# A change to a kernel

A Trainium2 kernel in raw Bass. Each change is traced through the code before it is run; then its result is given, and at the end why.

## The inputs

From the reference program:

~~~python
D_MODEL = 1024
BATCH = 1
SEQ = 256
DEPTH = 2
GRID_W = 64
HEAD_DIM = 128
ATTN_WIDTH = D_MODEL
N_HEADS = ATTN_WIDTH // HEAD_DIM
N_KV_HEADS = 2
GROUP = N_HEADS // N_KV_HEADS
KV_WIDTH = N_KV_HEADS * HEAD_DIM
Q_BLOCK = 128
ROPE_THETA = 10000.0
ROPE_HALF = HEAD_DIM // 2
POOL_WINDOWS = (2, 4, 8, 16)
N_POOL_GROUPS = 4
POOL_WIDTH = D_MODEL // 2
POOL_GROUP_DIM = POOL_WIDTH // N_POOL_GROUPS
IN_COLS = ATTN_WIDTH + 2 * KV_WIDTH + POOL_WIDTH + 2 * D_MODEL
N_PEER_HEADS = 8
PEER_QUERY_DIM = 512
SUBKEY_DIM = PEER_QUERY_DIM // 2
N_KEYS = 128
N_EXPERTS = N_KEYS * N_KEYS
PEER_TOPK = 16
TOKEN_BLOCK = 128
N_ADA = 6
EPS = 1e-6
CTX_LEN = 256
N_HEADS_2 = 16
HEAD_DIM_2 = D_MODEL // N_HEADS_2
D_FF = 2816
N_MIXERS = 2
NA_KH_MAX = 8
NA_KW = 16
NA_QC = 16
NA_KBW = 2 * NA_KW
CONV_W = 3
ROPE_BASE = 10000.0
N_MOD = 9
N_NA_LAYERS = (DEPTH + N_MIXERS - 1) // N_MIXERS
N_CONV_LAYERS = DEPTH // N_MIXERS
DN_ALPHA = (2.0 * DEPTH) ** 0.25
LN_EPS = 1e-6
def setup_inputs(seed=0):
    out = dict(first_inputs(seed))
    for name, value in second_inputs(seed + 1).items():
        if name != "x":
            out[name + "_2"] = value
    return out
def setup_inputs(seed=0):
    import zlib
    import numpy as np
    out = dict(_drawn_inputs(seed))
    spreads = {}
    factors = {'ada_b': 3.935,
     'norm_mix_w': 3.745,
     'q_norm_w': 8.0,
     'k_norm_w': 8.0,
     'pool_scale': 4.09,
     'norm_ffn_w': 2.795,
     'ctx_2': 200.0,
     'ada_b_2': 4.44,
     'na_rpb_2': 64.0,
     'c_ctx_2': 8.0}
    for name, (base, spread) in spreads.items():
        noise = np.random.default_rng([zlib.crc32(name.encode()), seed]).standard_normal(out[name].shape)
        drawn = base * np.exp(spread * noise) if base else spread * noise
        out[name] = jnp.asarray(drawn.astype(out[name].dtype))
    for name, factor in factors.items():
        out[name] = (out[name] * factor).astype(out[name].dtype)
    return out
~~~

## The kernel

This version passes the check below. Parts that the changes do not touch are left out, as marked.

~~~python
from collections import namedtuple
import numpy as np
import concourse.bass as bass
from concourse import mybir
from concourse.alu_op_type import AluOpType as ALU
F32 = mybir.dt.float32
F32R = mybir.dt.float32r
U32 = mybir.dt.uint32
ACT = mybir.ActivationFunctionType
AX = mybir.AxisListType
P = 128
D = 1024
KT = D // P
T = 256
# ... lines 15 to 25 left out
HEADS2, HEAD_DIM2 = 16, 64
# ... lines 27 to 175 left out
def build(nc, ctx, stream, columns, tables, x_in, ctx_in, rpb, c_rows, h_spill, c_spill, out):
# ... lines 177 to 228 left out
    banks = [ctx.enter_context(nc.psum_tensor(f"bank{i}", [P, 512], F32)) for i in range(8)]
# ... lines 230 to 302 left out
    xh_ready = sem("xh_ready")
# ... lines 304 to 327 left out
    pv_done = sem("pv_done")
# ... lines 329 to 447 left out
    def _(pool):
# ... lines 449 to 497 left out
        for qb in range(TT):
            for r2 in range(2):
                row = 2 * qb + r2
                dst = arena[64 * r2:64 * r2 + 64, BIAS + qb * HEADS2 * T:BIAS + (qb + 1) * HEADS2 * T]
                pool.dma_start(dst.rearrange("p (h r) -> p h r", h=HEADS2),
# ... lines 503 to 513 left out
    def _(act):
# ... lines 515 to 639 left out
        def token_root(bank, func, dst, updates=0):
# ... lines 641 to 832 left out
        before = DEPTH * HEADS
# ... lines 834 to 847 left out
        for n in range(HEADS2):
# ... lines 849 to 854 left out
            if n + 2 < HEADS2:
# ... lines 856 to 885 left out
    def _(dve):
# ... lines 887 to 1479 left out
            add_bias(0, 2, 16, 24, sides=2)
            residual_factor(0, 0, 1, 0.5)
        hooks[15] = context_gate
        pairs(stages["ffn.0.0"], 2, ffn_combine, hooks, then=stages["ffn.0.0.x"], opened=True)
        dve.wait_ge(view_ready, 1)
        def context_sum():
            stream_sum(factor_of_sum, ctx_tiles, evacuated)
        factor_of_sum = lambda k: scale[:, k:k + 1]
        def context_inverse():
            invert(rms)
            add_bias(0, 2, 24, 40, sides=2)
            operand_coefficients(0, 24, 1, "ln_g.0.0", "ln_b.0.0")
        def context_normed():
            step(tt_op(ctx_tiles, ctx_tiles, spread(rms, KT), MUL))
            settle()
        hooks = {-1: context_sum, 0: lambda: centre(ctx_tiles), 5: context_inverse, 6: context_normed}
        hooks.update(pieces(8, ctx_tiles, None, shift, first_pair))
        pairs(stages["ffn.0.0.x"], 2, ffn_combine, hooks, then=stages["kv_ctx"])
        residual_factor(0, 0, 0, 0.5)
        st = stages["kv_ctx"]
        product(st, None, 0, 1)
        dve.wait_ge(view_ready, 1 + KT)
        stream_sum(factor_of_sum, X_, evacuated)
        product(st, None, 1, 3)
        operand_coefficients(0, 24, 0, "ln_g.0.0", "ln_b.0.0")
        stream_coefficients("ln_g.0.0", "ln_b.0.0")
        centre(X_)
        product(st, None, 3, 9)
        invert(rms)
        product(st, None, 9, 11)
        for n, piece in pieces(11, X_, rms, shift, second_pair).items():
            piece()
            product(st, None, n, n + 1, then=stages["qkv"])
        st = stages["qkv"]
        dve.wait_ge(bias_loaded, 16 * TT * 2)
        both = A(BIAS, TT * HEADS2 * T).rearrange("p (n c) -> p n c", c=GRID_W)
        eighth = TT * HEADS2 * ROWS // 8
        for n in range(8):
            part = both[:, n * eighth:(n + 1) * eighth, :]
            step(tt_op(part, part, spread(mask, eighth), ADD))
            product(st, None, n, n + 1)
        product(st, None, 8, 10)
        def rope2(at, cos, sin, c, n):
            x = tiles(at + 512 * c, 2)
            step(tt_op(tiles(TMP, 2), x, spread(cos, 2), MUL))
            settle()
            dve.wait_ge(swapped, seen("swapped"))
            tt_op(x, banks[c][:, :].rearrange("p (n w) -> p n w", w=T), spread(sin, 2), MUL).then_inc(turned_used, 1)
            dve.wait_ge(turned_used, 5 * DEPTH + n + 1)
            tt_op(x, x, tiles(TMP, 2), ADD).then_inc(roped, 1)
            dve.wait_ge(roped, 5 * DEPTH + n + 1)
        for c, (a, b) in enumerate(((10, 12), (12, 13), (13, 15), (15, 18))):
            rope2(QT, cos2_q, sin2_q, c, c)
            update_view((c,))
            product(st, None, a, b)
        for c, (a, b) in enumerate(((18, 20), (20, 21), (21, 23), (23, 24))):
            rope2(KTL, cos2, sin2, c, 4 + c)
            update_view((4 + c,))
            product(st, None, a, b, then=stages["na_o"])
        before = DEPTH * HEADS
        def maxes2(n):
            t, qb = divmod(n, 2)
            o = 8 * (n % 4)
            for i in range(2):
                bank = banks[4 * (n % 2) + i]
                dve.wait_ge(scores_ready, before + 2 * n + i + 1)
                step(tt_op(bank[:, 0:T], bank[:, 0:T], A(BIAS + (qb * HEADS2 + 2 * t + i) * T, T), ADD))
            for i in range(2):
                dve.wait_ge(dve_step, steps.n - 1)
                step(dve.reduce_max(small[:, o + i:o + i + 1], banks[4 * (n % 2) + i][:, :], AX.X))
            settle()
            dve.tensor_scalar(small[:, o + 2:o + 4], small[:, o:o + 2], -1.0, None, MUL).then_inc(negmax_ready, 1)
        def normalise2(n):
            o = 8 * (n % 4)
            dve.wait_ge(exp_done, 2 * before + 2 * n + 2)
            step(dve.reciprocal(small[:, o + 6:o + 8], small[:, o + 4:o + 6]))
            settle()
            for i in range(2):
                p = A(PR2 + (n % 2) * 1024 + i * 512, 512)
                dve.tensor_scalar(p, p, small[:, o + 6 + i:o + 7 + i], None, MUL).then_inc(probs_ready, 1)
        maxes2(0)
        maxes2(1)
        normalise2(0)
        for n in range(HEADS2):
            if n + 2 < HEADS2:
                maxes2(n + 2)
            if n + 1 < HEADS2:
                normalise2(n + 1)
            if n % 2 == 0 and n:
                rest_of_head(n // 2 - 1)
        rest_of_head(KT - 1)
        dve.wait_ge(view_ready, 1 + 2 * KT)
        add_bias(0, 2, 40, 48)
        add_bias(0, 2, 48, 72)
        residual_factor(0, 24, 0, 1.0)
        def coefficients(l, which, next_l, next_base):
            name = (f"ln_g.{l}.{which}", f"ln_b.{l}.{which}")
            operand_coefficients(next_l, next_base, 0, *name)
            stream_coefficients(*name)
        def layer_norm(then):
            centre(X_)
            lo(then, 1)
            invert(rms)
            operand(X_, modul, factor, shift, rms)
        def ffn(name, l, which, updates, then, after=None):
            def coefficients_after():
                if name == "ffn.1.1":
                    add_bias(1, 2, 64, 72)
                residual_factor(l, 0 if which == 0 else 48, 0, 0.5)
                if after is not None:
                    dve.wait_ge(view_ready, 1 + KT * updates)
                    add_bias(1, 2, *((0, 24) if after == (1, 0) else (24, 40)))
                    coefficients(l, which, *after)
            hooks = {n + 1: lambda n=n: update_view((2 * n, 2 * n + 1)) for n in range(4)}
            hooks[8] = coefficients_after
            pairs(stages[name], 2, ffn_combine, hooks, then=then, opened=True)
            dve.wait_ge(view_ready, 1 + KT * updates)
            stream_sum(factor_of_sum, X_, evacuated)
        coefficients(0, 1, 0, 48)
        product(stages["na_o"], residual(lambda k: scale[:, bass.ds(k, 1)]), then=stages["ffn.0.1"])
        layer_norm(stages["ffn.0.1"])
        ffn("ffn.0.1", 0, 2, 3, stages["ffn.1.0"], (1, 0))
        layer_norm(stages["ffn.1.0"])
        ffn("ffn.1.0", 1, 0, 4, stages["conv_in"], (1, 24))
        layer_norm(stages["conv_in"])
        st = stages["conv_in"]
        cu, conv = tiles(CU, KT, T + 2), tiles(CT, KT)
        b_gate, c_gate, hv = tiles(CONV, KT), tiles(CONV + 8 * T, KT), tiles(CONV + 16 * T, KT)
        product(st, None, 0, 3, opened=True)
        for k in range(KT):
            update_view((k,))
            product(st, None, 3 + k, 4 + k)
        product(st, None, 11, 12)
        step(dve.memset(A(CU, KT * (T + 2)), 0.0))
        settle()
        product(st, None, 12, 17)
        def convolve(k):
            dve.wait_ge(group_free, 2 + st.g + 16 + k + 1)
            step(tt_op(cu[:, k, 1:1 + T], c_gate[:, k, :], hv[:, k, :], MUL))
            settle()
            step(dve.tensor_scalar(conv[:, k, :], cu[:, k, 0:T], column("conv.0", k), None, MUL))
            for tap in (1, 2):
                settle()
                step(dve.scalar_tensor_tensor(conv[:, k, :], cu[:, k, tap:tap + T], column(f"conv.{tap}", k),
                                              conv[:, k, :], MUL, ADD))
            settle()
            tt_op(modul[:, k, :], conv[:, k, :], b_gate[:, k, :], MUL).then_inc(m_ready, 1)
        for k in range(KT - 1):
            product(st, None, 17 + k, 18 + k, then=stages["conv_o"])
            convolve(k)
        rest((0, 1, 2, 3, 4, 5), modul)
        convolve(KT - 1)
        rest((6, 7), modul)
        dve.wait_ge(view_ready, 1 + 5 * KT)
        add_bias(1, 2, 40, 64)
        residual_factor(1, 24, 0, 1.0)
        coefficients(1, 1, 1, 48)
        product(stages["conv_o"], residual(lambda k: scale[:, bass.ds(k, 1)]), then=stages["ffn.1.1"])
        layer_norm(stages["ffn.1.1"])
        ffn("ffn.1.1", 1, 2, 6, None)
        centre(X_)
        invert(rms)
        for k in range(KT):
            tt_op(X[:, k, :], X[:, k, :], rms, MUL).then_inc(centred, 1)
    @block.tensor
    def _(pe):
        seen = Seen()
        acts = [0]
        pe.sem_inc(halves_free, SLOTS)
        pe.sem_inc(onehots_free, 2)
        pe.sem_inc(group_free, 2)
# ... lines 1651 to 1815 left out
        def keep_busy(n, bank):
            for _ in range(n):
                pe.matmul(bank[:, 0:P], mean_d[:, :], mean_d[:, :], start=True, stop=True)
# ... lines 1819 to 1822 left out
        for l in range(DEPTH):
# ... lines 1824 to 1826 left out
            keep_busy(14 if l else 12, banks[0])
# ... lines 1828 to 1908 left out
            keep_busy(14, banks[7])
            product(stages[f"w_out.{l}"])
            mean_square(SQ, banks[6])
            keep_busy(14, banks[0])
# ... lines 1913 to 1972 left out
            turn_sum()
            column_mean(ctx_tiles, banks[6], evacuated, "evacuated")
        pairs(stages["ffn.0.0.x"], 2,
              {-1: context_mean,
               3: lambda: mean_square(ZSQ, banks[7])}, second_pair, sum_read)
        finish_acc()
        st = stages["kv_ctx"]
        product(st, 0, 1)
        turn_sum()
        product(st, 1, 3)
        column_mean(X_, banks[6], evacuated, "evacuated")
        product(st, 3, 8)
        mean_square(ZSQ, banks[7])
        product(st, 8, 16)
        def values(kts):
            for kt in kts:
                src = VT if kt < 2 else VTC
                for c in range(2):
                    if kt != 2:
                        pe.wait_ge(v_ready, 2 + 2 * ((kt + 2) % 4 - 1) + c + 1)
                    for f in range(4):
                        last = pe.transpose(banks[6 + c][:, f * P:(f + 1) * P],
                                            A(src + (4 * c + f) * T + (kt % 2) * P, P), ident[:, :])
                    last.then_inc(v_transposed, 1)
        def swap(at, c, n):
            if n >= 4:
                pe.wait_ge(turned_used, 5 * DEPTH + n - 3)
            pe.matmul(banks[c][:, :], swap2, A(at + 512 * c, 512), start=True, stop=True).then_inc(swapped, 1)
        product(stages["qkv"], 0, 4, second_pair)
        pe.wait_ge(rms_ready, 2 * DEPTH + 3)
        pe.wait_ge(centred, 2 * KT)
        pe.wait_ge(group_free, 2 + st.g + 16)
        values((2, 3))
        st = stages["qkv"]
        product(st, 4, 10, second_pair)
        pe.wait_ge(group_free, 2 + st.g + 8)
        for c in range(4):
            swap(QT, c, c)
        product(st, 10, 18, second_pair)
        pe.wait_ge(group_free, 2 + st.g + 16)
        for c in range(4):
            swap(KTL, c, 4 + c)
        product(st, 18, 24, second_pair)
        pe.wait_ge(group_free, 2 + st.g + 24)
        values((0, 1))
        before = DEPTH * HEADS
        def scores2(n):
            t, qb = divmod(n, 2)
            at = t * T
            for keys, k_at in enumerate((KTL, KTC)):
                for i in range(2):
                    part = slice(64 * i, 64 * i + 64)
                    if n >= 2 and keys == 0:
                        pe.wait_ge(exp_done, 2 * before + 2 * (n - 2) + i + 1)
                    last = pe.matmul(banks[4 * (n % 2) + i][:, keys * T:(keys + 1) * T],
                                     arena[part, QT + at + qb * P:QT + at + (qb + 1) * P],
                                     arena[part, k_at + at:k_at + at + T], start=True, stop=True)
                    if keys:
                        last.then_inc(scores_ready, 1)
        def turn_probs2(n):
            for i in range(2):
                pe.wait_ge(probs_ready, 2 * before + 2 * n + i + 1)
                if n:
                    pe.wait_ge(pt_copied, 2 * 8 + 2 * (n - 1) + i + 1)
                for kt in range(4):
                    last = pe.transpose(banks[2 + i][:, kt * P:(kt + 1) * P],
                                        A(PR2 + (n % 2) * 1024 + i * 512 + kt * P, P), ident[:, :])
                last.then_inc(transposed, 1)
        def values2(n):
            t, qb = divmod(n, 2)
            if qb == 0 and t >= 2:
                pe.wait_ge(xl_ready, made["na_o"] - KT + t - 1)
            for i in range(2):
                pe.wait_ge(pt_copied, 2 * 8 + 2 * n + i + 1)
            for kt in range(4):
                for i in range(2):
                    last = pe.matmul(banks[6 + t % 2][64 * i:64 * i + 64, qb * P:(qb + 1) * P],
                                     A(VNAT + kt * D + (2 * t + i) * HEAD_DIM2, HEAD_DIM2),
                                     A(PT2 + (n % 2) * 1024 + i * 512 + kt * P, P), start=kt == 0, stop=kt == 3)
            last.then_inc(pv_done, 1)
        pe.wait_ge(roped, 5 * DEPTH + 8)
        scores2(0)
        scores2(1)
        turn_probs2(0)
        pe.wait_ge(v_ready, 2 + 8)
        for n in range(HEADS2):
            if n + 2 < HEADS2:
                scores2(n + 2)
# ... lines 2061 to 2066 stand in the diff
            mean_square(ZSQ, banks[7])
            keep_busy(14, banks[0])
        seen.at["group_free"] = 2 + stages["na_o"].g
        stream_norm(group_free, "group_free")
        pairs(stages["ffn.0.1"], 2, opened=True)
        finish_acc()
        turn_sum()
        stream_norm(evacuated, "evacuated")
        pairs(stages["ffn.1.0"], 2, opened=True)
        finish_acc()
        turn_sum()
        stream_norm(evacuated, "evacuated")
        product(stages["conv_in"], opened=True)
        keep_busy(10, banks[0])
        product(stages["conv_o"])
        seen.at["group_free"] = 2 + stages["conv_o"].g
        stream_norm(group_free, "group_free")
        pairs(stages["ffn.1.1"], 2, opened=True)
        finish_acc()
        turn_sum()
        stream_norm(evacuated, "evacuated")
def shape_tables():
    at, n = table_places()
    out = np.zeros((P, n), np.float32)
    def put(name, value):
        a, w = at[name]
        out[:, a:a + w] = value
    put("ident", np.eye(P, dtype=np.float32))
    put("iota", np.arange(P, dtype=np.float32)[None])
    t = np.arange(T)
    row, col = (t // GRID_W).astype(np.float32), (t % GRID_W).astype(np.float32)
    def rope(prefix, head, inv):
        quarter = head // 4
        d = np.arange(P) % head
        half = d // (2 * quarter)
        freq = inv[d % quarter]
        ang = np.where(half[:, None] == 0, row[None], col[None]).astype(freq.dtype) * freq[:, None]
        second = (d // quarter) % 2
        put(f"cos{prefix}", np.cos(ang))
        put(f"sin{prefix}", np.sin(ang) * np.where(second == 1, 1.0, -1.0)[:, None].astype(ang.dtype))
        partner = np.arange(P) + np.where(second == 1, -quarter, quarter)
        swap = np.zeros((P, P), np.float32)
        swap[partner, np.arange(P)] = 1.0
        put(f"swap{prefix}", swap)
    inv1 = (1.0 / (np.float32(10000.0) ** (np.arange(0, 64, 2, dtype=np.float32) / np.float32(64)))).astype(np.float32)
    rope("1", HEAD_DIM, inv1)
    rope("2", HEAD_DIM2, 10000.0 ** (-np.arange(16) / 16))
    for name in ("cos2", "sin2"):
        a, w = at[name]
        put(name + "_q", out[:, a:a + w] * HEAD_DIM2 ** -0.5)
    counts = [np.clip(t + w // 2, 0, T) - np.clip(t - w // 2, 0, T) for w in POOL_WINDOWS]
    put("inv_count", np.concatenate([1.0 / c for c in counts])[None])
    qc, kc = np.arange(GRID_W)[:, None], np.arange(GRID_W)[None]
    first = np.clip(qc - NA_KW // 2, 0, GRID_W - NA_KW)
    ok = (kc >= first) & (kc < first + NA_KW)
    put("mask", np.tile(np.where(ok, 0.0, MASKED), (2, 1)))
    return out
def tile_units(w):
    n = w.shape[1] // P
    return w.reshape(KT, P, n, P).transpose(2, 1, 0, 3).reshape(n, P, UNIT)
def column_units(w):
    return w.reshape(D, -1, P).transpose(1, 2, 0)
def fill_stream(i):
    stages, _, _, _, _, fold_at, placed = plan()
    stream = np.empty((placed, P, UNIT), np.float32)
    def put(name, units):
        at = stages[name].source
        stream[at:at + len(units)] = units
    for l in range(DEPTH):
        put(f"w_in.{l}", tile_units(i["w_in"][l]))
        put(f"attn_o.{l}", tile_units(i["w_attn_o"][l]))
        mix = np.zeros((1, P, UNIT), np.float32)
        mix[0, :, :POOL_GROUPS * P] = i["pool_mix_w"][l].transpose(1, 0, 2).reshape(P, -1)
        put(f"pool_mix.{l}", mix)
        put(f"pool_o.{l}", i["w_pool_o"][l].reshape(POOL_GROUPS, P, UNIT))
        put(f"w_out.{l}", tile_units(i["w_out"][l]))
        put(f"query.{l}", tile_units(i["w_query"][l]))
        put(f"sub_keys.{l}", i["sub_keys"][l].reshape(4, 4, KEYS, 2, P).transpose(0, 4, 1, 3, 2).reshape(4, P, UNIT))
        put(f"expert_u.{l}", i["expert_u"][l].reshape(KEYS, KEYS, KT, P).transpose(1, 3, 2, 0).reshape(KEYS, P, UNIT))
        put(f"expert_v.{l}", i["expert_v"][l].reshape(KEYS, KEYS, UNIT).transpose(1, 0, 2))
# ... lines 2147 to 2186 left out
def skewed_bias(rpb):
    pad = GRID_W - NA_KW
    padded = np.zeros((HEADS2, RPB_H, RPB_W + 2 * pad), np.float32)
    padded[:, :, pad:pad + RPB_W] = rpb
    rows = [padded[:, :, GRID_W - 1 - qc:2 * GRID_W - 1 - qc] for qc in range(GRID_W)]
    return np.stack(rows).reshape(GRID_W, HEADS2, RPB_H * GRID_W)
# ... lines 2193 to 2212 left out
~~~

## The check

Each version is built for the chip and then run in the instruction-level simulator with its race detector on. The run must end, and the outputs must be finite and agree with the reference within bounds. A version can fail by a data race, a semaphore race, a deadlock, NaN or inf, wrong values, a read of memory that it has not written, or a refusal by the build. The simulator fills memory that was never written with NaN and refuses most reads of bytes that still belong to an earlier tile.

## Change 1, to the kernel above

~~~diff
--- before.py
+++ after.py
@@ -2061,6 +2061,7 @@
             if n + 1 < HEADS2:
                 turn_probs2(n + 1)
             values2(n)
+            keep_busy(3, banks[7][:, T:2 * T])
         product(stages["na_o"])
         def stream_norm(semaphore, name):
             column_mean(X_, banks[6], semaphore, name)
~~~

### Trace

1. The single hunk adds `keep_busy(3, banks[7][:, T:2 * T])` after `values2(n)` in the TensorE loop over `n in range(HEADS2)`, 16 trips. It touches PSUM `banks[7]` and reads `mean_d`. No semaphore is incremented or waited on.

2. Operands. The body is `pe.matmul(bank[:, 0:P], mean_d[:, :], mean_d[:, :], start=True, stop=True)`. With T = 256 and P = 128, the slice `[:, 256:512]` followed by `[:, 0:128]` gives columns 256 to 383 of bank 7, bytes 1024 to 1535, on all 128 partitions. That fits one bank, and PSUM is the legal target. The earlier calls pass a tensor, this one passes an access pattern; slicing an access pattern again already occurs in `part = both[:, n * eighth:(n + 1) * eighth, :]`. `mean_d` was read by TensorE in `keep_busy(14 if l else 12, banks[0])` long before, so it holds written data; its writer is left out.

3. Who else writes bank 7 in the loop? `values2` writes `banks[6 + t % 2][64 * i:64 * i + 64, qb * P:(qb + 1) * P]`, with `t, qb = divmod(n, 2)`. Trips 0, 1: bank 6. Trips 2, 3: bank 7, columns 0 to 127 and 128 to 255. Trips 6, 7, 10, 11, 14, 15: bank 7 again. The columns 256 to 383 are disjoint from these, so no result bytes are overwritten. `scores2` uses banks 0, 1, 4, 5 and `turn_probs2` banks 2, 3.

4. Does `start=True` break an open accumulation? The Trainium skill, PSUM — Partial Sum Buffer, states that a first matmul clears the written-bits of the whole bank on the quadrants it writes, leaving the data. Each `values2` group runs `start=kt == 0` to `stop=kt == 3` inside one call, and the added matmuls follow it; matmuls complete in program order. The next group, at `qb = 1`, opens with its own `start`. No group is open when the bits clear, so the values survive.

5. Do other engines use bank 7 while the added matmuls run? The same page states that a TensorE write and a ScalarE or VectorE access to one bank and quadrant collide even on disjoint columns. The added matmuls cover all four quadrants. The result of head pair t must leave PSUM through ScalarE or VectorE. `last.then_inc(pv_done, 1)` releases it, and the bank is handed back by `if qb == 0 and t >= 2: pe.wait_ge(xl_ready, made["na_o"] - KT + t - 1)`. At t = 3 (trip 6) the count is base + 2, which covers pairs 0 and 1. The window in which a reader owns bank 7 for t = 1 therefore runs from the `pv_done` of trip 3 to the wait in trip 6.

6. Added matmuls inside that window: those of trips 3, 4 and 5. Trip 3: `values2(3)` increments `pv_done`, and the three matmuls issue directly behind it with no wait and no increment. That increment alone does not order a reader that it releases after them, since they come after the signalling instruction. They are not ordered after the reader either. The lines that copy bank 7 out are left out.

7. Could a later increment order the reader? Suppose it were held until after trip 3's matmuls by `scores_ready` or `transposed` of trip 4. On VectorE, `rest_of_head(n // 2 - 1)` for pair 1 runs at n = 4, after `maxes2(6)` and `normalise2(5)`. `scores2(6)` is issued in TensorE trip 4, so this call follows trip 3's matmuls. Trip 4's matmuls follow `pe.wait_ge(probs_ready, ...)` for `normalise2(5)`, which precedes `rest_of_head(1)`, and `xl_ready` at base + 1, which covers pair 0 only. Trip 5's follow `normalise2(6)`, issued after `rest_of_head(1)`. So trip 4's matmuls remain unordered with that call. For a ScalarE copy, the printed waits `pt_copied` and `exp_done` concern other data, and no increment follows the added matmuls within a trip.

8. Remaining places. Trips 0 and 1 write bank 7 after `pe.wait_ge(v_ready, 2 + 8)`; `values` raises `v_transposed` eight times over banks 6 and 7, and the count 10 takes in all eight copies. Trip 15 repeats step 6: `pv_done` for pair 7 is followed at once by three writes to bank 7, and `rest_of_head(KT - 1)` comes after the loop. No count changes, so no deadlock or semaphore race arises, and no space is added.

9. Weighing. The build should accept the operands (step 2), and the accumulations stay right (step 4). The added writes land in bank 7 on every trip, between `pv_done` and the `xl_ready` wait that guards the bank's readers, first at trips 3 and 4. The bytes differ, but the conflict is by bank and quadrant. The forecast is a PSUM bank conflict reported as a data race; a pass would need a detector that compares bytes only.

Verdict before the run: it fails with a data race (chance of passing: 14 in 100).

### Result

The version failed with a data race.

~~~text
PsumBankConflict: PSUM bank conflict (core 0): PE WRITE(bank7) and the earlier Activation READ(bank7) both use PSUM bank 7, partitions 0-31, and nothing orders them: the earlier instruction is Activation instruction #3379 and engine PE is only synchronized with Activation instructions through #3376.
Prior Instruction I-9428 : ACT Activation wait:S[pv_done]>=20 out=[dt.float32r@XHL_set+512:[[4096, 128], [1, 256]]] in=[dt.float32@bank7_set:[[512, 128], [1, 256]], 0, 1, 0] func=ActivationFunctionType.Copy  update:S[xh_ready]++1
Current Instruction I-34573 :  PE Matmult out=[dt.float32@bank7_set+256:[[512, 128], [1, 128]]] in=[dt.float32@mean_d_set:[[128, 128], [1, 128]], dt.float32@mean_d_set:[[128, 128], [1, 128]]] start_tensor_calc=True stop_tensor_calc=True tile_size=(128, 128) tile_position=(0, 0) 
~~~

## Trying a fix

Steps 5 to 7 found it. PE's `bank7_set+256` write is the added matmul; Activation instruction #3379, I-9428, is step 6's unprinted copier, likely pair 1 (`pv_done` 20 after trip 3, if earlier layers give 16). PE is synchronized only through #3376. The added `banks[7]` argument is at fault.

~~~diff
--- before.py
+++ after.py
@@ -2062,5 +2062,5 @@
                 turn_probs2(n + 1)
             values2(n)
-            keep_busy(3, banks[7][:, T:2 * T])
+            keep_busy(3, banks[4 * ((n + 1) % 2)][:, T:2 * T])
         product(stages["na_o"])
         def stream_norm(semaphore, name):
~~~

`turn_probs2(n + 1)` waits for `probs_ready`, which `normalise2(n + 1)` raises after both `exp_done` counts, so that head's score banks are read out. `scores2(n + 3)` reopens them with `start=True`. Trip 15 takes bank 0, whose `scores2(14)` was released in `turn_probs2(14)`. Score n + 2 occupies the other pair. No count or space changes. The risk is a left-out late reader of banks 0 or 4, which looks unlikely. Chance of passing: 92 in 100.

The patched version passed the check.

The run confirms that the check finds no conflict with the filler in banks 0 and 4; the patched version was not run on a chip. The patch cures the fault: `turn_probs2` already waits on `probs_ready` before the filler, so no wait is added, and all three matmuls per trip stay. That the reader copies pair 1, and that no late reader uses banks 0 or 4, were guesses at left-out lines.

## Why change 1 failed

The rule comes from the Trainium skill, PSUM — Partial Sum Buffer: two engines need an order on one bank and quadrant, even on disjoint columns. In the original kernel the bank 7 writes of pairs 3, 5 and 7 follow the `xl_ready` wait, those of pair 1 follow `pe.wait_ge(v_ready, 2 + 8)`, and each pair's writes end with its second `pv_done`.

By that page a chip raises `PSUM_COLLISION` and may read wrong data if the two overlap (not run).

The trace in hindsight. Step 9 is too wide: the added writes reach bank 7 on every trip, yet those of trips 0 to 2, 6, 10 and 14 lie outside the window between a pair's last `pv_done` and the `xl_ready` wait. Step 5 holds and decided it: its window takes in trip 4's added matmuls, which no wait in that trip orders after the copy of pair 1. Steps 5 and 7 rested on left-out lines for the reader, for what `xl_ready` counts and for `rest_of_head`; step 8 did so for what the count 10 of `v_ready` covers. The result settles that the reader is a ScalarE copy, which step 7 treated only briefly beside the VectorE call, that the detector compares banks and not bytes, and that the build accepts the twice-sliced operand, which the patched version keeps. Whether `rest_of_head` reads bank 7 stays open. Step 7 sets `pt_copied` and `exp_done` aside because they concern other data, which is not enough of a reason: the message counts how far PE is synchronized by Activation instruction number, whatever the data, so what matters is whether the awaited increment comes after the copy in that engine's stream. The message shows that for this matmul no wait did so.

To carry over. For a filler matmul added into unused columns of a PSUM bank, check on each trip that semaphores order it, before or after, against every ScalarE or VectorE access to the same bank and quadrant. Placing it after the wait that returns the bank and before the increment that releases the next reader does this; free columns alone give no protection.
